# A change to a kernel

A Trainium2 kernel in raw Bass. Each change is traced through the code before it is run; then its result is given, and at the end why.

## The inputs

From the reference program:

~~~python
D_MODEL = 1024
BATCH = 1
SEQ = 1024
DEPTH = 1
DEC_BATCH = 8
DEC_SEQ = 1
PAST_LEN = 8192
PAGE_SIZE = 128
D_MIX = 2 * D_MODEL
D_SSD = D_MIX // 2
SSD_HEAD_DIM = 64
SSD_HEADS = D_SSD // SSD_HEAD_DIM
SSD_STATE = 128
SSD_GROUPS = 2
CONV_K = 4
SSD_CONV_DIM = D_SSD + 2 * SSD_GROUPS * SSD_STATE
D_MLSTM = D_MIX - D_SSD
MLSTM_HEADS = 4
MLSTM_DK = D_MLSTM // MLSTM_HEADS
MLSTM_DV = D_MLSTM // MLSTM_HEADS
CHUNK = 128
PEER_HEADS = 8
PEER_NKEYS = 128
PEER_EXPERTS = PEER_NKEYS * PEER_NKEYS
PEER_DKEY = 256
PEER_TOPK = 16
PEER_BLOCK = 256
ALPHA = (2.0 * DEPTH) ** 0.25
BETA = (8.0 * DEPTH) ** -0.25
LN_EPS = 1e-5
IN_SPLITS = (D_SSD, SSD_CONV_DIM, SSD_HEADS, D_MLSTM, D_MLSTM, D_MLSTM, MLSTM_HEADS, MLSTM_HEADS)
IN_COLS = sum(IN_SPLITS)
kernel_name = 'hybrid_ssd_mlstm_peer_step'
~~~

The reference program's inputs, by name, type and shape:

~~~text
x_prompt: float32 [1, 1024, 1024]
x_sample: float32 [8, 1, 1024]
state_ssd: float32 [1, 8, 16, 64, 128]
state_ssd_conv: float32 [1, 8, 3, 1536]
state_mlstm_c: float32 [1, 8, 4, 256, 256]
state_mlstm_n: float32 [1, 8, 4, 256]
state_mlstm_m: float32 [1, 8, 4]
state_mlstm_conv: float32 [1, 8, 3, 1024]
w_in: float32 [1, 1024, 5656]
conv_ssd_w: float32 [1, 4, 1536]
conv_ssd_b: float32 [1, 1536]
dt_bias: float32 [1, 16]
a_log: float32 [1, 16]
d_skip: float32 [1, 16]
ssd_norm_g: float32 [1, 1024]
conv_m_w: float32 [1, 4, 1024]
conv_m_b: float32 [1, 1024]
w_mq: float32 [1, 4, 256, 256]
w_mk: float32 [1, 4, 256, 256]
b_igate: float32 [1, 4]
b_fgate: float32 [1, 4]
mlstm_norm_g: float32 [1, 4, 256]
w_out: float32 [1, 2048, 1024]
ln1_g: float32 [1, 1024]
ln1_b: float32 [1, 1024]
peer_wq: float32 [1, 1024, 2048]
peer_keys: float32 [1, 8, 2, 128, 128]
peer_u: float32 [1, 16384, 1024]
peer_v: float32 [1, 16384, 1024]
ln2_g: float32 [1, 1024]
ln2_b: float32 [1, 1024]
~~~

## The kernel

This version passes the check below. Parts that the changes do not touch are left out, as marked.

~~~python
import concourse.bass as bass
from concourse import mybir
from concourse.alu_op_type import AluOpType as ALU
from contextlib import ExitStack
import numpy as np
P = 128
D = 1024
KD = D // P
SEQ = 1024
CH = 128
NCH = SEQ // CH
NSMP = 8
# ... lines 13 to 19 left out
PH, NK, TOPK = 8, 128, 16
# ... lines 21 to 26 left out
ALPHA = 2.0 ** 0.25
# ... lines 28 to 31 left out
NB = 4
class Chain:
    def __init__(self, eng, sem, base=0, plain=None):
        self.eng, self.sem, self.base, self.plain, self.n = eng, sem, base, plain, 0
    def link(self, ins):
        ins.then_inc(self.sem, 1)
        self.n += 1
        self.eng.wait_ge(self.sem, self.base + self.n)
# ... lines 40 to 53 left out
def free(eng, sem, value):
    if not isinstance(value, int) or value > 0:
        eng.wait_ge(sem, value)
def build(nc, a, o):
# ... lines 58 to 70 left out
    with top:
        phase_sems = []
        def sem(name):
            phase_sems.append(nc.alloc_semaphore(name=name))
            return phase_sems[-1]
# ... lines 76 to 79 left out
        PB = top.enter_context(nc.psum_tensor("PB", [P, 8, 512], f32))
        ident = top.enter_context(nc.sbuf_tensor("ident", [P, P], f32))
        def two(b):
            return PB[:, b:b + 2, :].rearrange("p a n -> p (a n)")
        with ExitStack() as ctx:
            def sb(name, shape, dt=f32):
                return ctx.enter_context(nc.sbuf_tensor(name, shape, dt))
# ... lines 87 to 386 left out
        s_wo = [nc.alloc_semaphore(name=f"w_out{n}") for n in range(4)]
        with ExitStack() as late:
            wo = late.enter_context(nc.sbuf_tensor("wo", [P, 16, D], f32))
# ... lines 390 to 397 left out
def build_scan(nc, a, o, ctx, sem, PB, ident, two, wo, s_wo, mt0, cht_d, chs_d, tok_d, rows_d, rows_s_d, bc_d, mixt_d):
# ... lines 399 to 401 left out
    V, S, G, T = nc.vector, nc.scalar, nc.gpsimd, nc.tensor
    B = NSMP
    def sb(name, shape, dt=f32):
        return ctx.enter_context(nc.sbuf_tensor(name, shape, dt))
# ... lines 406 to 415 left out
    def wide(ap, n):
        return ap.unsqueeze(2).to_broadcast([ap.shape[0], ap.shape[1], n])
# ... lines 418 to 431 left out
    stt, mv, rs = sb("stt", [P, MH, 6]), sb("mv", [P, MH, 2]), sb("rs", [P, 5])
# ... lines 433 to 461 left out
        V.tensor_tensor_reduce(out=sq[0:r, :], in0=y, in1=y, scale=1.0 / D, scalar=EPS,
                               op0=ALU.mult, op1=ALU.add, accum_out=rs[0:r, 0:1])
# ... lines 464 to 517 left out
    with nc.Block() as block:
# ... lines 519 to 546 left out
                sp.sem_inc(s["passed"], 1)
# ... lines 548 to 597 left out
                pe.sem_inc(s["passed"], 1)
# ... lines 599 to 620 left out
                pe.sem_inc(s["passed"], 1)
# ... lines 622 to 853 left out
        def _(dve):
# ... lines 855 to 943 left out
            dve.wait_ge(s["stored"], 16 * NCH)
            V.memset(mixT[:, :, :], 0.0).then_inc(s["pad"], 1)
def build_peer(nc, a, o, L_):
    f32, f32r, u32 = mybir.dt.float32, mybir.dt.float32r, mybir.dt.uint32
    ACT = mybir.ActivationFunctionType
    X = mybir.AxisListType.X
    PB, ident, two, sem, wo, s_wo = (L_[k] for k in ("PB", "ident", "two", "sem", "wo", "s_wo"))
    mixt_d, wp_d = (L_[k] for k in ("mixt_d", "wp_d"))
    V, S, T = nc.vector, nc.scalar, nc.tensor
    GATHERED, DENSE, SAMPLE = 5, (5, 6, 7), 8
    ORDER = (0, 1, 5, 6, 2, 7, 3, 4, 8)
    PICK = {t: p for p, t in enumerate(ORDER)}
    NP = len(ORDER)
    ND = len(DENSE)
# ... lines 958 to 966 stand in the diff
    def dram(name, shape, dt=f32):
        return nc.dram_tensor(name, shape, dt).ap()
    x1_d = dram("x1all_d", (NPAD, D))
    xt_d = dram("xt_d", (ND, P, KD, CH))
    pk_d = dram("pk_d", (NCH + 1, P, 4, HK))
# ... lines 972 to 994 stand in the diff
        with ExitStack() as first:
            first.enter_context(nc.sbuf_tensor("wo_hold", [P, 16, D], f32))
            wp = first.enter_context(nc.sbuf_tensor("wp", [P, NHC, KD, NK], f32))
        with ExitStack() as second:
            def sb2(name, shape):
                return second.enter_context(nc.sbuf_tensor(name, shape, f32))
# ... lines 1001 to 1004 left out
            it = sb2("it", [P, ND, 3, HK])
            oha, ohb = sb2("oha", [P, 2, 4, P]), sb2("ohb", [P, 2, 4, P])
            sb2("v_hold", [P, 896 + 3 * D + 6 * D])
            xraw = sb2("xraw", [P, KD, TD])
        x1g_b = sb("x1gb", [P, D])[:, :]
# ... lines 1010 to 1022 left out
        x1 = sb("x1", [P, D])
        x1T = sb("x1T", [P, KD, CH])
        gb1, gb2 = sb("gb1", [P, D]), sb("gb2", [P, D])
# ... lines 1026 to 1050 stand in the diff
        ixs = sb("ixs", [P, NSMP], u32)
# ... lines 1052 to 1059 stand in the diff
            "pkl pkt pkc oh gmm gev xdl xdh xdlo ut utc utl g1 hgs ws g2 x1dl tr trc sgel gz go").split()}
        s_wp = [sem(f"w_scores{n}") for n in range(4)]
        s_mt = [sem(f"mixt{n}") for n in range(2)]
        s_u = [sem(f"u_rows{n}") for n in range(NB)]
        s_v = [sem(f"v_rows{n}") for n in range(NB)]
# ... lines 1065 to 1070 stand in the diff
        s_vb = [sem(f"v_block{n}") for n in range(8)]
        s_gb = [sem(f"gates_in{n}") for n in range(2)]
# ... lines 1073 to 1075 left out
        with nc.Block() as block:
            @block.sync
            def _(sp):
# ... lines 1079 to 1083 left out
                def load_x(p):
# ... lines 1085 to 1088 left out
                    sp.dma_start(x1[:, :], a["x_tok"][tok(ORDER[p]), :]).then_inc(s["xr"], 16)
                def wide(dst, name, done):
                    sp.dma_start(dst, a[name].partition_broadcast(P)).then_inc(done, 16)
                def load_x1g(c):
                    sp.wait_ge(s["x1st"], 16 * PICK[c])
                    sp.dma_start(x1g[c], x1_d[tok(c), :]).then_inc(s_xg[(c - 1) % 2], 16)
                def load_gix(c):
# ... lines 1096 to 1101 stand in the diff
                    elif b == 3:
                        sp.wait_ge(s["gmm"], GQ)
                    else:
                        sp.wait_ge(s["ut"], 2 * (b - 3))
                    sp.dma_start(ubd[b % 4], a["peer_u"][b * P:(b + 1) * P, :]).then_inc(s_ub[b % 4], 16)
                def load_v(b):
                    if b < 3:
                        sp.wait_ge(s["sco"], 4 * NP)
# ... lines 1110 to 1115 left out
                    sp.dma_start(vbd[b % 8], a["peer_v"][b * P:(b + 1) * P, :]).then_inc(s_vb[b % 8], 16)
# ... lines 1117 to 1129 left out
                wide(gb1[:, :], "ln1_g", s["gl1"])
                wide(gb2[:, :], "ln1_b", s["gl2"])
                load_mt(1, 0)
                for j in range(NHC):
# ... lines 1134 to 1141 stand in the diff
                for t in range(SD):
                    q, at = background(t)
                    p = q + 1
                    if at == 0 and q + 2 < NP:
# ... lines 1146 to 1206 stand in the diff
                load_g(0)
                load_g(1)
                for b in range(NBLK):
# ... lines 1210 to 1212 left out
                        load_v(b + 7)
                    if b % 8 == 1 and 8 < b < NBLK - 8:
# ... lines 1215 to 1224 stand in the diff
                        sp.wait_ge(s["mixg"], 4 * NP - 3)
                        sp.wait_ge(s["x1st"], 16 * PICK[SAMPLE])
                        for n in range(3):
# ... lines 1228 to 1234 stand in the diff
                for n in range(len(x1s), NSMP):
                    sp.wait_ge(s["dot"], U_SLOTS + n - len(x1s) + 1)
# ... lines 1237 to 1241 left out
            def _(pool):
                nc.gpsimd.iota(iou, [[1, P]], 0, 0).then_inc(s["iou"], 1)
                pool.wait_ge(s["iou"], 1)
                def gather(buf, table, index, done):
# ... lines 1246 to 1258 stand in the diff
                        pool.wait_ge(s_gix[c % 2], 16 * (c // 2 if c % 2 == 0 else (c + 1) // 2))
                    if t == U_SLOTS:
                        pool.wait_ge(s["trc"], 1)
                    if t < U_SLOTS + NSMP:
# ... lines 1263 to 1275 stand in the diff
                            pool.wait_ge(s["xdh"], 1)
                        nc.gpsimd.tensor_tensor(xds[:, 1, 2 * k:2 * k + 2, :], xraw[:, 2 * k:2 * k + 2, :],
                                                xds[:, 0, 2 * k:2 * k + 2, :].bitcast(f32), ALU.subtract).then_inc(s["xdlo"], 1)
                for b in range(NSMP):
                    if b < NB:
                        v_free(U_SLOTS - NB + b)
                    else:
                        pool.wait_ge(s["dot"], U_SLOTS + NSMP)
                    pool.sem_inc(s["passed"], 1)
                    gather((vbf if b < NB else ub)[:, b % NB, :], "peer_v", ixs[:, b:b + 1], s_vs[b])
            @block.vector
            def _(dve):
                ch = Chain(dve, c_p, 0, s["passed"])
                def norm1(p, step):
                    if step == 0:
                        dve.wait_ge(s["mixg"], 4 * p + 1)
                        dve.wait_ge(s["xr"], 16 * (p + 1))
                        V.scalar_tensor_tensor(x1[:, :], x1[:, :], ALPHA, two(2), ALU.mult, ALU.add).then_inc(s["stt"], 1)
                        dve.wait_ge(s["stt"], p + 1)
                    elif step == 1:
                        V.bn_stats(st6[:, 0, :], x1[:, 0:512])
                        ch.link_plain(V.bn_stats(st6[:, 1, :], x1[:, 512:D]))
                    elif step == 2:
                        ch.link(V.bn_aggr(mv[:, :], st6[:, :, :]))
                        V.tensor_scalar(mv[:, 1:2], mv[:, 1:2], EPS, None, ALU.add).then_inc(s["var"], 1)
                    elif step == 3:
# ... lines 1302 to 1316 stand in the diff
                    return ch.n
                def past(n):
                    dve.wait_ge(c_p, n)
                    dve.sem_inc(s["passed"], 1)
# ... lines 1321 to 1338 left out
                def pick(p, part, step):
                    nh = 4 if p else 2
                    h0 = nh * part
                    hs, ls = slice(h0, h0 + nh), slice(2 * h0, 2 * (h0 + nh))
# ... lines 1343 to 1348 left out
                    if step < nh:
                        if step % 2 == 0:
                            dve.wait_ge(s["scc"], 4 * p + (h0 + step) // 2 + 1)
# ... lines 1352 to 1354 left out
                    if step == 0:
                        ch.link(V.tensor_copy(idf[:, ls, :], idx[:, ls, :]))
                        V.tensor_copy(steps1[:, :, 0:1], idx_of[:, :, 0, 0:1])
                        V.tensor_tensor(steps1[:, :, 1:TOPK], idx_of[:, :, 0, 1:TOPK], idx_of[:, :, 0, 0:TOPK - 1], ALU.subtract)
                        for lo, i0, ni, nj in ((0, 0, 2, 16), (32, 2, 2, 8), (48, 4, 4, 4), (64, 8, 8, 2)):
                            last = V.tensor_tensor(sums[:, :, lo:lo + ni * nj].rearrange("p h (x y) -> p h x y", x=ni),
                                                   pairs_of[:, :, 0, i0:i0 + ni].unsqueeze(3).to_broadcast([P, nh, ni, nj]),
                                                   pairs_of[:, :, 1, 0:nj].unsqueeze(2).to_broadcast([P, nh, ni, nj]), ALU.add)
# ... lines 1363 to 1387 stand in the diff
                        ch.link(V.tensor_tensor(q4, q4, by.unsqueeze(2).to_broadcast([P, nh, TOPK, TOPK]), ALU.mult))
                        ch.link(V.tensor_reduce(res[:, n, hs, :].rearrange("p h k -> p (h k)"), eqh, X, ALU.add))
                    else:
# ... lines 1391 to 1404 stand in the diff
                            ch.link(last)
# ... lines 1406 to 1412 stand in the diff
                        ch.link(V.bn_aggr(mv7[:, :], st7[:, :, :]))
                        V.tensor_scalar(mv7[:, 1:2], mv7[:, 1:2], EPS, None, ALU.add).then_inc(s["yvar"], 1)
                    elif step == 5:
# ... lines 1416 to 1444 stand in the diff
                    j = b // 8
                    if b % 8 == 0:
# ... lines 1447 to 1451 left out
                def u_low(b, x):
                    dve.wait_ge(s["utc"], 2 * b + x + 1)
                    V.tensor_tensor(uts[:, b % 2, 1, 4 * x:4 * x + 4, :].rearrange("p k e -> p (k e)"), PB[:, 7, :],
                                    uts[:, b % 2, 0, 4 * x:4 * x + 4, :].rearrange("p k e -> p (k e)").bitcast(f32), ALU.subtract).then_inc(s["utl"], 1)
                dve.wait_ge(s["iou"], 1)
# ... lines 1457 to 1462 stand in the diff
                for step in range(6):
                    norm1(0, step)
                dve.wait_ge(s["x1"], 1)
                V.tensor_copy(x1g_a[:, :], x1[:, :]).then_inc(s["x1c"], 1)
                dve.wait_ge(s["x1c"], 1)
                for step in range(8):
                    pick(0, 0, step)
# ... lines 1470 to 1477 stand in the diff
                        if block_slot(b) == t:
                            u_low(b + 1, 1)
                    if t < U_SLOTS + NSMP:
                        dve.wait_ge(s_u[t % NB], 16 * (t // NB + 1))
                        if t < U_SLOTS:
                            if t % CH == 0 and c:
                                dve.wait_ge(s_xg[(c - 1) % 2], 16 * ((c + 1) // 2))
                            by, into = x1g[c], hid[:, h % 2, k:k + 1]
                        else:
                            b = t - U_SLOTS
                            dve.wait_ge(s_xs[b % len(x1s)], 16 * (b // len(x1s) + 1))
# ... lines 1489 to 1503 stand in the diff
                        n = ACC0[t]
# ... lines 1505 to 1524 stand in the diff
                    for step in range(24):
                        if 1 + step * 21 // 23 == t:
                            pick(0, 1 + step // 8, step % 8)
                    if 1 <= q < NP:
                        for step in range(22):
# ... lines 1530 to 1537 left out
                    if t == 316:
# ... lines 1539 to 1541 left out
                        dve.wait_ge(s["sco"], 4 * NP)
# ... lines 1543 to 1578 left out
                V.tensor_scalar(mv[0:r, 1:2], mv[0:r, 1:2], EPS, None, ALU.add).then_inc(s["yvar"], 1)
# ... lines 1580 to 1582 left out
                V.scalar_tensor_tensor(x1[0:r, :], x1[0:r, :], mv[0:r, 1:2], gb2[0:r, :], ALU.mult, ALU.add).then_inc(s["y"], 1)
            @block.scalar
            def _(act):
# ... lines 1586 to 1590 left out
                def root1(p):
                    act.wait_ge(s["var"], p + 1)
                    S.activation(mv[:, 1:2], mv[:, 1:2], ACT.Sqrt).then_inc(s["sq"], 1)
# ... lines 1594 to 1596 left out
                def evac_x1(p):
# ... lines 1598 to 1601 left out
                    S.copy(x1T[:, :, :].rearrange("p k t -> p (k t)"), two(6)).then_inc(s["x1tc"], 1)
                def exp(p, part):
# ... lines 1604 to 1610 stand in the diff
                        act.dma_start(o["y"][tok(r), :], acc[r]).then_inc(s["stored"], 16)
                    else:
                        act.dma_start(o["y"][tok(r), :], x1d[:, r - GATHERED, :]).then_inc(s["stored"], 16)
                def evac_gates(q):
# ... lines 1615 to 1618 left out
                    t0 = (q % 8) * 4
# ... lines 1620 to 1638 left out
                evac_scores(0, 0)
                evac_scores(0, 1)
# ... lines 1641 to 1657 stand in the diff
                    if q + 1 < NP:
                        if at == (4 if q else 11):
                            root1(q + 1)
                        if at == (12 if q else 16):
                            act.wait_ge(s["x1"], q + 2)
                            act.dma_start(x1_d[tok(ORDER[q + 1]), :], x1[:, :]).then_inc(s["x1st"], 16)
                        if at == (14 if q else 17):
                            evac_x1(q + 1)
                        if at == 16 and ORDER[q + 1] in DENSE:
                            act.wait_ge(s["x1tc"], q + 2)
                            act.dma_start(xt_d[DENSE.index(ORDER[q + 1])], x1T[:, :, :]).then_inc(s["xtst"], 16)
# ... lines 1669 to 1720 left out
            def _(pe):
# ... lines 1722 to 1734 left out
                    pe.sem_inc(s["passed"], 1)
# ... lines 1736 to 1754 left out
                    pe.sem_inc(s["passed"], 1)
# ... lines 1756 to 1770 left out
                def block_v(b):
                    if b == 0:
                        pe.wait_ge(s["ysum"], 3)
# ... lines 1774 to 1789 left out
                    mix(1, j)
                for i in range(16, 32):
# ... lines 1792 to 1808 stand in the diff
                                mix(2, j)
                        if t == 16:
# ... lines 1811 to 1826 left out
                    if t in (243, 244, 245):
                        d = t - 243
                        if d == 0:
                            pe.wait_ge(s["stt"], NP)
# ... lines 1831 to 1833 left out
                        pe.sem_inc(s["passed"], 1)
# ... lines 1835 to 1850 left out
                        pe.sem_inc(s["passed"], 1)
# ... lines 1852 to 1876 left out
def kernel(x_prompt, x_sample, state_ssd, state_ssd_conv, state_mlstm_c, state_mlstm_n, state_mlstm_m,
# ... lines 1878 to 1890 left out
    row = np.zeros((D, P), w.dtype)
# ... lines 1892 to 1946 left out
~~~

## The check

Each version is built for the chip and then run in the instruction-level simulator with its race detector on. The run must end, and the outputs must be finite and agree with the reference within bounds. A version can fail by a data race, a semaphore race, a deadlock, NaN or inf, wrong values, a read of memory that it has not written, or a refusal by the build. The simulator fills memory that was never written with NaN and refuses most reads of bytes that still belong to an earlier tile. The race detector takes semaphore waits and drains, with what follows from them, as order. Queue order serves between TensorE's matmuls and transposes, except in the row-tile case below; on another engine it does not order a compute instruction's write after an earlier compute instruction's read, whatever the distance. It also counts as data races, when nothing orders them, two engines on one PSUM bank and 32-partition quadrant, reads included; two matmuls from different row tiles of one tiling mode into one bank and quadrant; and two Pool instructions in which different Q7 cores both read or both write the same 16 partitions, the cores being counted from each operand's start partition. A wait on an engine's compute instruction covers its earlier compute instructions. Most reads of SBUF or PSUM bytes last written under another tensor's name are refused, padding included.

## Change 1, to the kernel above

~~~diff
--- before.py
+++ after.py
@@ -958,9 +958,9 @@
     TD = ND * CH
     HK = PH * TOPK
     U_SLOTS = GATHERED * CH
-    LAG = TOPK
+    LAG, LAG_PE, SD = TOPK, TOPK + 4, 320
+    PE_ROWS = SD - LAG_PE
     SLOTS = U_SLOTS + LAG
-    SD = 320
     NBLK = NE // P
     GQ = TD // 4
     NG32 = TD // 32
@@ -972,23 +972,26 @@
     gd_d = dram("gd_d", (NG32, P, NBLK * 32))
     def background(s):
         return (0, s) if s < 24 else ((s + 12) // 36, (s + 12) % 36)
-    def by_pe(v):
-        s = v + LAG
-        if s >= SD:
-            return False
-        return not (s % 16 in (3, 8, 13) and (s < 144 or 168 <= s < 272 or 296 <= s))
-    n_pe = [0]
-    for v in range(U_SLOTS):
-        n_pe.append(n_pe[-1] + by_pe(v))
-    n_ax = [v - n_pe[v] for v in range(U_SLOTS + 1)]
+    def v_rows(t):
+        if t < LAG_PE:
+            return ()
+        if t < SD:
+            return (t - LAG_PE,)
+        if t < SD + LAG_PE - LAG:
+            v = PE_ROWS + 2 * (t - SD)
+            return (v, v + 1)
+        return (t - LAG,)
+    def by_dve(v):
+        return max(0, v - PE_ROWS)
     def parts_before(p):
         return 2 * p + 2 if p else 0
     def quad_slot(q):
         return 246 + q * 72 // GQ
     def block_slot(b):
         return SD + 1 + b * 13 // 5
-    NORM2 = (144, 272, 400, 528)
-    ACC0 = {2: 0, 164: 1, 292: 2, 390: 3, 440: 4}
+    SUMS = (CH + LAG_PE, 2 * CH + LAG_PE)
+    NORM2 = (258, 278, 400, 528)
+    ACC0 = {302: 2, 390: 3, 440: 4}
     with ExitStack() as ctx:
         def sb(name, shape, dt=f32):
             return ctx.enter_context(nc.sbuf_tensor(name, shape, dt))
@@ -1026,25 +1029,25 @@
         vals = sb("vals", [P, NHC, TOPK])
         idx = sb("idx", [P, NHC, TOPK], u32)
         idf = idx[:, :, :].bitcast(f32)
-        topv = sb("topv", [P, PH, TOPK])
         pos = sb("pos", [P, PH, TOPK], u32)
-        pa = sb("pa", [P, 2, PH, TOPK], u32)
-        paf = pa[:, :, :, :].bitcast(f32)
+        pa = sb("pa", [P, PH, TOPK], u32)
+        paf = (pos[:, :, :].bitcast(f32), pa[:, :, :].bitcast(f32))
         iof = sb("iof", [P, P])
         iou = work[:, 0:P].bitcast(mybir.dt.int32)
         starts = sb("starts", [P, TOPK])
         io = iof[:, 0:TOPK]
         ones4 = sb("ones4", [P, TOPK], u32)
         res = sb("res", [P, 4, PH, TOPK])
-        res_ix = res[:, 3, :, :].bitcast(u32)
+        topv = res[:, 0, :, :]
+        res_ix = res[:, 3, :, :].rearrange("p h k -> p (h k)").bitcast(u32)
         exf = sb("exf", [P, PH, TOPK])
-        gt = sb("gt", [P, PH, TOPK])
         sg = sb("sg", [P, PH])
         st6, mv = sb("st6", [P, 2, 6]), sb("mv1", [P, 2])
         ub, vbf = sb("ub", [P, NB, D]), sb("vbf", [P, NB, D])
         gix = [sb(f"gix{n}", [P, 2, PH, TOPK]) for n in range(2)]
-        hid, wg = sb("hid", [P, 2, TOPK]), sb("wg", [P, 2, TOPK])
-        dg = sb("dg", [P, 2, P])
+        gixv = [sb(f"gixv{n}", [P, HK], u32)[:, :] for n in range(2)]
+        hid, wg, wgv = sb("hid", [P, 2, TOPK]), sb("wg", [P, 2, TOPK]), sb("wgv", [P, 2, TOPK])
+        dg, fold = sb("dg", [P, 2, 2, 64]), sb("fold", [P, 64])
         x1g_a, acc_a = sb("x1g", [P, D]), sb("acc", [P, D])
         st7, mv7 = sb("st7", [P, 2, 6]), sb("mv7", [P, 2])
         mvd = sb("mvd", [P, ND, 2])
@@ -1052,8 +1055,13 @@
         ggs, hids = sb("ggs", [P, NSMP]), sb("hids", [P, NSMP])
         acc_b = x1T[:, :, :].rearrange("p k t -> p (k t)")
         x1s = (work[:, 0:D], work[:, D:2 * D], mt[:, :, :, :].rearrange("p a j t -> p (a j t)"), x1g_a[:, :], acc_b)
-        x1g = (x1g_a[:, :], x1g_a[:, :], x1g_b, x1g_a[:, :], x1g_b)
-        acc = (acc_a[:, :], acc_a[:, :], acc_a[:, :], acc_b, acc_a[:, :])
+        x1g = (x1g_a[:, :], acc_a[:, :], x1g_b, x1g_a[:, :], x1g_b)
+        acc = (x1g_a[:, :], acc_a[:, :], acc_a[:, :], acc_b, acc_a[:, :])
+        gixu = [g[:, 1, :, :].rearrange("p h k -> p (h k)").bitcast(u32) for g in gix]
+        def gates_of(p):
+            return res[:, 2, :, :] if p else gix[0][:, 0, :, :]
+        def pair_major(row):
+            return row.rearrange("p (a h m) -> p h m a", a=2, h=PH)
         s = {n: sem("pk_" + n) for n in (
             "xr gl1 gl2 mixg stt var sq mulg x1 x1c x1st x1t x1tc xtst sco scc hf top0 exp0 pick pkst "
             "iota iou passed ix0 dot gelu gate diag pv ax acc0 ysum yvar ysq ymul y stored "
@@ -1065,6 +1073,8 @@
         s_vs = [sem(f"smp_v{n}") for n in range(NSMP)]
         s_xs = [sem(f"smp_x{n}") for n in range(len(x1s))]
         s_gix = [sem(f"picks{n}") for n in range(2)]
+        s_gixv = [sem(f"v_picks{n}") for n in range(2)]
+        s_wgv = [sem(f"v_gates{n}") for n in range(2)]
         s_xg = [sem(f"x1g{n}") for n in range(2)]
         s_gst = [sem(f"gates_out{n}") for n in range(2)]
         s_ub = [sem(f"u_block{n}") for n in range(4)]
@@ -1096,6 +1106,27 @@
                     sp.wait_ge(s["pkst"], 16 * PICK[c])
                     sp.dma_start(gix[c % 2][:, :, :, :],
                                  pk_d[c, :, 2:4, :].rearrange("p a (h k) -> p a h k", h=PH)).then_inc(s_gix[c % 2], 16)
+                def load_first_gixv(part):
+                    sp.wait_ge(s["ix0"], part + 1)
+                    for e in range(2):
+                        for g in range(2):
+                            sp.dma_start(gixv[0][64 * e:64 * e + 64, 64 * g + 16 * part:64 * g + 16 * part + 16],
+                                         gixu[0][64 * g:64 * g + 64, 64 * e + 16 * part:64 * e + 16 * part + 16]).then_inc(s_gixv[0], 16)
+                def load_gixv(c):
+                    sp.wait_ge(s["pkst"], 16 * PICK[c])
+                    if c == 2:
+                        sp.wait_ge(s["pv"], CH // 2)
+                    for e in range(2):
+                        for g in range(2):
+                            sp.dma_start(gixv[c % 2][64 * e:64 * e + 64, 64 * g:64 * g + 64],
+                                         pk_d[c, 64 * g:64 * g + 64, 3, 64 * e:64 * e + 64].bitcast(u32)).then_inc(s_gixv[c % 2], 16)
+                def turn_gates(hv):
+                    sp.wait_ge(s["gate"], hv + 1)
+                    free(sp, s["diag"], 8 * (hv - 1))
+                    for e in range(2):
+                        for g in range(2):
+                            sp.dma_start(wgv[64 * e:64 * e + 64, hv % 2, 8 * g:8 * g + 8],
+                                         wg[64 * g:64 * g + 64, hv % 2, 8 * e:8 * e + 8]).then_inc(s_wgv[hv % 2], 16)
                 def load_u(b):
                     if b < 3:
                         sp.wait_ge(s["pkt"], ND)
@@ -1134,8 +1165,6 @@
                     load_wp(j)
                 load_mt(1, 1)
                 load_x(1)
-                sp.wait_ge(s["x1"], 1)
-                wide(gb2[:, :], "ln2_g", s["gl2"])
                 load_mt(1, 2)
                 load_mt(1, 3)
                 load_mt(2, 0)
@@ -1146,61 +1175,50 @@
                         load_mt(q + 2, 1)
                     if at == 6 and q + 2 < NP:
                         load_mt(q + 2, 2)
-                    if at == 8 and p < NP:
-                        sp.wait_ge(s["mulg"], p + 1)
-                        wide(gb1[:, :], "ln1_b", s["gl1"])
                     if at == 10 and q + 2 < NP:
                         load_mt(q + 2, 3)
-                    if at == 12 and p + 1 < NP:
-                        sp.wait_ge(s["x1"], p + 1)
-                        wide(gb1[:, :], "ln1_g", s["gl1"])
                     if at == 15 and p + 1 < NP:
                         load_x(p + 1)
                     if (t == 22 or at == 32) and q + 3 < NP:
                         load_mt(q + 3, 0)
+                    if t in (1, 8, 15, 23):
+                        load_first_gixv(t // 7)
                     if t == 64:
                         load_gix(1)
-                    if t == 128:
-                        sp.wait_ge(s["dot"], CH)
-                        sp.wait_ge(s["acc0"], 1)
+                        load_gixv(1)
                         load_x1g(1)
-                    if t == 152:
-                        sp.wait_ge(s["ymul"], 1)
-                        wide(gb2[:, :], "ln2_b", s["gl2"])
-                    if t == 157:
-                        sp.wait_ge(s["y"], 1)
-                        wide(gb2[:, :], "ln2_g", s["gl2"])
                     if t == 172:
                         sp.wait_ge(s["ysum"], 1)
                         load_gix(2)
+                        load_gixv(2)
                     if t == 242:
                         sp.wait_ge(s["mixg"], 4 * NP - 3)
                         for d in range(ND):
                             sp.wait_ge(s["pkst"], 16 * PICK[DENSE[d]])
                             sp.dma_start(pkd[:, d, :, :], pk_d[DENSE[d], :, 0:3, :]).then_inc(s["pkl"], 16)
                         load_x1g(2)
-                    if t == 256:
-                        sp.wait_ge(s["dot"], 2 * CH)
-                        sp.wait_ge(s["acc0"], 2)
-                        load_x1g(3)
+                    if t == 254:
+                        sp.wait_ge(s["x1"], NP)
+                        wide(gb1[:, :], "ln2_g", s["gl1"])
+                        wide(gb2[:, :], "ln2_b", s["gl2"])
                     if t == 274:
                         sp.wait_ge(s["sco"], 4 * NP)
                         for d in range(ND):
                             sp.wait_ge(s["xtst"], 16 * (d + 1))
                             sp.dma_start(xraw[:, :, d * CH:(d + 1) * CH], xt_d[d]).then_inc(s["xdl"], 16)
-                        sp.wait_ge(s["x1"], NP)
-                        wide(gb1[:, :], "ln2_g", s["gl1"])
-                    if t == 280:
-                        sp.wait_ge(s["ymul"], 2)
-                        wide(gb2[:, :], "ln2_b", s["gl2"])
                     if t == 286:
                         sp.wait_ge(s["ysum"], 2)
                         load_gix(3)
+                    if t >= TOPK and t % TOPK == 0 and t // TOPK <= (PE_ROWS + TOPK - 1) // TOPK:
+                        turn_gates(t // TOPK - 1)
                     if t == 300:
                         for b in range(3):
                             load_u(b)
                         for b in range(3):
                             load_v(b)
+                    if t == 304:
+                        sp.wait_ge(s["stored"], 16)
+                        load_x1g(3)
                 load_u(3)
                 for b in range(3, 7):
                     load_v(b)
@@ -1215,10 +1233,10 @@
                         load_g(b // 8 + 1)
                     if block_slot(b) <= 386 < block_slot(b + 1):
                         sp.wait_ge(s["dot"], 3 * CH)
-                        sp.wait_ge(s["acc0"], 3)
+                        sp.wait_ge(s["acc0"], 1)
                         load_x1g(4)
                     if block_slot(b) <= 408 < block_slot(b + 1):
-                        sp.wait_ge(s["ax"], n_ax[3 * CH])
+                        sp.wait_ge(s["ax"], by_dve(3 * CH))
                         load_gix(4)
                     if block_slot(b) <= 420 < block_slot(b + 1):
                         sp.wait_ge(s["pick"], NP - 1)
@@ -1228,7 +1246,7 @@
                             load_xs(n)
                     if block_slot(b) <= 560 < block_slot(b + 1):
                         sp.wait_ge(s["dot"], 4 * CH)
-                        sp.wait_ge(s["acc0"], 4)
+                        sp.wait_ge(s["acc0"], 3)
                         load_xs(3)
                         sp.wait_ge(s["stored"], 16 * 4)
                         load_xs(4)
@@ -1246,13 +1264,23 @@
                     pool.indirect_dma_start(out=buf, out_offset=None, in_=a[table],
                                             in_offset=bass.IndirectOffsetOnAxis(ap=index, axis=0)).then_inc(done, 16)
                 def v_free(v):
-                    if v >= 0 and by_pe(v):
-                        pool.wait_ge(s["pv"], n_pe[v + 1])
+                    if 0 <= v < PE_ROWS:
+                        pool.wait_ge(s["pv"], v // 2 + 1)
                     elif v >= 0:
-                        pool.wait_ge(s["ax"], n_ax[v + 1])
+                        pool.wait_ge(s["ax"], by_dve(v + 1))
+                def gather_v(v):
+                    n, h, k = v // CH % 2, v % CH // TOPK, v % TOPK
+                    m, e = k // 2, k % 2
+                    if v < CH and v % 32 == 0:
+                        pool.wait_ge(s_gixv[0], 64 * (v // 32 + 1))
+                    elif v % CH == 0 and v < PE_ROWS:
+                        pool.wait_ge(s_gixv[n], 64 * (1 if n else 5))
+                    v_free(v - NB)
+                    pool.sem_inc(s["passed"], 1)
+                    at = 64 * e + 8 * h + m
+                    gather(vbf[:, v % NB, :], "peer_v", (gixv if v < PE_ROWS else gixu)[n][:, at:at + 1], s_v[v % NB])
                 for t in range(SLOTS):
                     c, h, k = t // CH, t % CH // TOPK, t % TOPK
-                    v = t - LAG
                     if t < CH and t % 32 == 0:
                         pool.wait_ge(s["ix0"], t // 32 + 1)
                     if 0 < c < GATHERED and t % CH == 0:
@@ -1263,13 +1291,12 @@
                         free(pool, s["dot"], t - 3)
                     pool.sem_inc(s["passed"], 1)
                     if t < U_SLOTS:
-                        gather(ub[:, t % NB, :], "peer_u", gix[c % 2][:, 1, h, k:k + 1].bitcast(u32), s_u[t % NB])
+                        at = 64 * (k % 2) + 8 * h + k // 2
+                        gather(ub[:, t % NB, :], "peer_u", gixu[c % 2][:, at:at + 1], s_u[t % NB])
                     elif t < U_SLOTS + NSMP:
                         gather(ub[:, t % NB, :], "peer_u", ixs[:, t - U_SLOTS:t - U_SLOTS + 1], s_u[t % NB])
-                    if v >= 0:
-                        v_free(v - NB)
-                        pool.sem_inc(s["passed"], 1)
-                        gather(vbf[:, v % NB, :], "peer_v", gix[v // CH % 2][:, 1, v % CH // TOPK, k:k + 1].bitcast(u32), s_v[v % NB])
+                    for v in v_rows(t):
+                        gather_v(v)
                     if t in (290, 292, 294, 296):
                         k = (t - 290) // 2
                         if k == 0:
@@ -1302,15 +1329,12 @@
                         dve.wait_ge(s["sq"], p + 1)
                         ch.link(V.reciprocal(mv[:, 1:2], mv[:, 1:2]))
                     elif step == 4:
-                        dve.wait_ge(s["gl1"], 16 * max(1, 2 * p - 1))
+                        dve.wait_ge(s["gl1"], 16)
                         V.scalar_tensor_tensor(x1[:, :], x1[:, :], mv[:, 0:1], gb1[:, :], ALU.subtract, ALU.mult).then_inc(s["mulg"], 1)
                         dve.wait_ge(s["mulg"], p + 1)
                     else:
-                        if p == 0:
-                            dve.wait_ge(s["gl2"], 16)
-                        else:
-                            dve.wait_ge(s["gl1"], 32 * p)
-                        V.scalar_tensor_tensor(x1[:, :], x1[:, :], mv[:, 1:2], (gb1 if p else gb2)[:, :], ALU.mult, ALU.add).then_inc(s["x1"], 1)
+                        dve.wait_ge(s["gl2"], 16)
+                        V.scalar_tensor_tensor(x1[:, :], x1[:, :], mv[:, 1:2], gb2[:, :], ALU.mult, ALU.add).then_inc(s["x1"], 1)
                 def mark(ins):
                     ins.then_inc(c_p, 1)
                     ch.n += 1
@@ -1363,25 +1387,25 @@
                         past(mark(last))
                         return
                     step -= 1
+                    if (part, step) == (0, 0) and p >= 2:
+                        dve.wait_ge(s["pkst"], 16 * (p - 1))
                     if step < nh // 2:
                         past(top16([(sums[:, n, :], topv[:, h0 + n, :], pos[:, h0 + n, :]) for n in (2 * step, 2 * step + 1)]))
                         return
                     step -= nh // 2
+                    gt = gates_of(p)[:, hs, :]
                     if step == 0:
-                        V.tensor_tensor(gt[:, hs, :], topv[:, hs, :], topv[:, hs, 0:1].to_broadcast([P, nh, TOPK]), ALU.subtract).then_inc(s["top0"], 1)
-                        n = mark(V.tensor_scalar(pa[:, 1, hs, :], pos[:, hs, :], 4, None, ALU.logical_shift_right))
-                        V.tensor_copy(paf[:, 0, hs, :], pos[:, hs, :])
-                        past(n)
-                        ch.link(V.tensor_scalar(pa[:, 1, hs, :], pa[:, 1, hs, :], 1, 1, ALU.max, ALU.subtract))
-                        ch.link(V.tensor_tensor(pa[:, 1, hs, :], ones4[:, :].unsqueeze(1).to_broadcast([P, nh, TOPK]), pa[:, 1, hs, :], ALU.logical_shift_right))
-                        ch.link(V.tensor_tensor(pa[:, 1, hs, :], pos[:, hs, :], pa[:, 1, hs, :], ALU.bitwise_and))
-                        ch.link(V.tensor_copy(paf[:, 1, hs, :], pa[:, 1, hs, :]))
+                        V.tensor_tensor(gt, topv[:, hs, :], topv[:, hs, 0:1].to_broadcast([P, nh, TOPK]), ALU.subtract).then_inc(s["top0"], 1)
+                        ch.link(V.tensor_scalar(pa[:, hs, :], pos[:, hs, :], 4, None, ALU.logical_shift_right))
+                        ch.link(V.tensor_scalar(pa[:, hs, :], pa[:, hs, :], 1, 1, ALU.max, ALU.subtract))
+                        ch.link(V.tensor_tensor(pa[:, hs, :], ones4[:, :].unsqueeze(1).to_broadcast([P, nh, TOPK]), pa[:, hs, :], ALU.logical_shift_right))
+                        ch.link(V.tensor_tensor(pa[:, hs, :], pos[:, hs, :], pa[:, hs, :], ALU.bitwise_and))
+                        V.tensor_copy(paf[0][:, hs, :], pos[:, hs, :])
+                        ch.link(V.tensor_copy(paf[1][:, hs, :], pa[:, hs, :]))
                     elif step < 3:
                         n = step - 1
-                        if (part, n) == (0, 0) and p >= 2:
-                            dve.wait_ge(s["pkst"], 16 * (p - 1))
                         eqh = here.rearrange("p (g k) -> p g k", k=TOPK)
-                        ch.link(V.tensor_tensor(eqh, paf[:, n, hs, :].rearrange("p h k -> p (h k)").unsqueeze(2).to_broadcast([P, nh * TOPK, TOPK]),
+                        ch.link(V.tensor_tensor(eqh, paf[n][:, hs, :].rearrange("p h k -> p (h k)").unsqueeze(2).to_broadcast([P, nh * TOPK, TOPK]),
                                                 (io if n else starts[:, :]).unsqueeze(1).to_broadcast([P, nh * TOPK, TOPK]), ALU.is_equal if n else ALU.is_ge))
                         q4 = eqh.rearrange("p (h k) x -> p h k x", h=nh)
                         by = idx_of[:, :, 1, :] if n else steps1[:, :, :]
@@ -1391,14 +1415,13 @@
                         V.scalar_tensor_tensor(exf[:, hs, :], res[:, 0, hs, :], float(NK), res[:, 1, hs, :], ALU.mult, ALU.add).then_inc(s["hf"], 1)
                         dve.wait_ge(s["hf"], count)
                         if p == 0:
-                            V.tensor_copy(gix[0][:, 1, hs, :].bitcast(u32), exf[:, hs, :]).then_inc(s["ix0"], 1)
+                            V.tensor_copy(pair_major(gixu[0])[:, hs, :, :], exf[:, hs, :].rearrange("p h (m a) -> p h m a", a=2)).then_inc(s["ix0"], 1)
                         else:
-                            V.tensor_copy(res_ix[:, hs, :], exf[:, hs, :])
+                            V.tensor_copy(pair_major(res_ix)[:, hs, :, :], exf[:, hs, :].rearrange("p h (m a) -> p h m a", a=2))
                         dve.wait_ge(s["exp0"], count)
-                        ch.link(V.tensor_reduce(sg[:, hs], gt[:, hs, :], X, ALU.add))
+                        ch.link(V.tensor_reduce(sg[:, hs], gt, X, ALU.add))
                         ch.link(V.reciprocal(sg[:, hs], sg[:, hs]))
-                        gate_to = gix[0][:, 0, hs, :] if p == 0 else res[:, 2, hs, :]
-                        last = V.tensor_tensor(gate_to, gt[:, hs, :], sg[:, hs].unsqueeze(2).to_broadcast([P, nh, TOPK]), ALU.mult)
+                        last = V.tensor_tensor(gt, gt, sg[:, hs].unsqueeze(2).to_broadcast([P, nh, TOPK]), ALU.mult)
                         if p and part:
                             last.then_inc(s["pick"], 1)
                         else:
@@ -1406,7 +1429,7 @@
                 def norm2(r, step):
                     y = acc[r]
                     if step == 1:
-                        dve.wait_ge(s["ax"], n_ax[(r + 1) * CH])
+                        free(dve, s["ax"], by_dve((r + 1) * CH))
                         V.bn_stats(st7[:, 0, :], y[:, 0:512])
                         ch.link_plain(V.bn_stats(st7[:, 1, :], y[:, 512:D]))
                     elif step == 2:
@@ -1416,29 +1439,26 @@
                         dve.wait_ge(s["ysq"], r + 1)
                         ch.link(V.reciprocal(mv7[:, 1:2], mv7[:, 1:2]))
                     elif step == 7:
-                        if r < 2:
-                            dve.wait_ge(s["gl2"], 32 * (r + 1))
-                        elif r == 2:
-                            dve.wait_ge(s["gl1"], 32 * NP - 16)
-                        V.scalar_tensor_tensor(y, y, mv7[:, 0:1], (gb2 if r < 2 else gb1)[:, :], ALU.subtract, ALU.mult).then_inc(s["ymul"], 1)
+                        dve.wait_ge(s["gl1"], 32)
+                        V.scalar_tensor_tensor(y, y, mv7[:, 0:1], gb1[:, :], ALU.subtract, ALU.mult).then_inc(s["ymul"], 1)
                         dve.wait_ge(s["ymul"], r + 1)
                     elif step == 12:
-                        if r < 2:
-                            dve.wait_ge(s["gl2"], 32 * (r + 1) + 16)
+                        dve.wait_ge(s["gl2"], 32)
                         V.scalar_tensor_tensor(y, y, mv7[:, 1:2], gb2[:, :], ALU.mult, ALU.add).then_inc(s["y"], 1)
                 def add_sums(r):
-                    last_v = min((r + 1) * CH, SD - LAG)
-                    dve.wait_ge(s["pv"], n_pe[last_v])
-                    free(dve, s["ax"], n_ax[last_v])
-                    V.tensor_tensor(acc[r], acc[r], two(0), ALU.add).then_inc(s["ysum"], 1)
+                    dve.wait_ge(s["pv"], min((r + 1) * CH, PE_ROWS) // 2)
+                    if r < 2:
+                        V.scalar_tensor_tensor(acc[r], x1g[r], ALPHA, two(0), ALU.mult, ALU.add).then_inc(s["ysum"], 1)
+                    else:
+                        V.tensor_tensor(acc[r], acc[r], two(0), ALU.add).then_inc(s["ysum"], 1)
                     dve.wait_ge(s["ysum"], r + 1)
                 def one_hots(q):
                     d, t0 = 4 * q // CH, 4 * q % CH
                     dve.wait_ge(s["pkc"], d + 1)
                     free(dve, s["gmm"], q - 1)
                     for x in range(4):
-                        V.scalar_tensor_tensor(oha[:, q % 2, x, :], iof[:, :], it[:, d, 0, t0 + x:t0 + x + 1],
-                                               it[:, d, 2, t0 + x:t0 + x + 1].to_broadcast([P, P]), ALU.is_equal, ALU.mult)
+                        V.tensor_scalar(oha[:, q % 2, x, :], iof[:, :], it[:, d, 0, t0 + x:t0 + x + 1],
+                                        it[:, d, 2, t0 + x:t0 + x + 1], ALU.is_equal, ALU.mult)
                     V.tensor_tensor(ohb[:, q % 2, :, :], iof[:, :].unsqueeze(1).to_broadcast([P, 4, P]),
                                     it[:, d, 1, t0:t0 + 4].unsqueeze(2).to_broadcast([P, 4, P]), ALU.is_equal).then_inc(s["oh"], 1)
                 def gated(b):
@@ -1457,6 +1477,7 @@
                 V.tensor_copy(iof[:, :], iou).then_inc(s["iota"], 1)
                 dve.wait_ge(s["iota"], 1)
                 V.memset(ones4[:, :], TOPK - 1)
+                V.tensor_tensor(fold[:, :], ident[:, 0:64], ident[:, 64:128], ALU.add)
                 for n, first_of in enumerate((0, 16, 32, 40, 48, 52, 56, 60, 64, 66, 68, 70, 72, 74, 76, 78)):
                     last = V.memset(starts[:, n:n + 1], float(first_of))
                 ch.link(last)
@@ -1470,8 +1491,6 @@
                 for t in range(SLOTS):
                     c, h, k = t // CH, t % CH // TOPK, t % TOPK
                     q, at = background(t)
-                    v = t - LAG
-                    hv, kv = v // TOPK, v % TOPK
                     if t == SD:
                         u_low(0, 0)
                     for b in range(NBLK - 1):
@@ -1489,15 +1508,18 @@
                             by, into = x1s[b % len(x1s)], hids[:, b:b + 1]
                         V.tensor_tensor_reduce(out=ub[:, t % NB, :], in0=ub[:, t % NB, :], in1=by, scale=1.0, scalar=0.0,
                                                op0=ALU.mult, op1=ALU.add, accum_out=into).then_inc(s["dot"], 1)
-                    if t % TOPK == 0 and v >= 0:
+                    if t % TOPK == 0 and t >= TOPK:
+                        hv = t // TOPK - 1
                         dve.wait_ge(s["gelu"], hv + 1)
-                        free(dve, s["diag"], n_pe[max(v - TOPK, 0)])
-                        if hv % PH == 0 and v:
-                            dve.wait_ge(s_gix[v // CH % 2], 16 * ((v // CH + 1) // 2))
-                        V.tensor_tensor(wg[:, hv % 2, :], hid[:, hv % 2, :], gix[v // CH % 2][:, 0, hv % PH, :], ALU.mult).then_inc(s["gate"], 1)
+                        if 2 <= hv <= (PE_ROWS - 1) // TOPK + 2:
+                            dve.wait_ge(s_wgv[hv % 2], 64 * (hv // 2))
+                        if hv % PH == 0 and hv:
+                            dve.wait_ge(s_gix[hv // PH % 2], 16 * ((hv // PH + 1) // 2))
+                        V.tensor_tensor(wg[:, hv % 2, :].rearrange("p (a m) -> p m a", a=2), hid[:, hv % 2, :].rearrange("p (m a) -> p m a", a=2),
+                                        gix[hv // PH % 2][:, 0, hv % PH, :].rearrange("p (m a) -> p m a", a=2), ALU.mult).then_inc(s["gate"], 1)
                         dve.wait_ge(s["gate"], hv + 1)
-                    if t in (NORM2[0], NORM2[1]):
-                        add_sums(NORM2.index(t))
+                    if t in SUMS:
+                        add_sums(SUMS.index(t))
                     if t == SD:
                         add_sums(2)
                     if t in ACC0:
@@ -1505,20 +1527,21 @@
                         if n == 3:
                             dve.wait_ge(s["sco"], 4 * NP)
                             dve.wait_ge(s["xtst"], 16 * ND)
-                        if n in (1, 2, 4):
-                            dve.wait_ge(s["stored"], 16 * {1: 1, 2: 2, 4: 3}[n])
-                        if n:
-                            dve.wait_ge(s_xg[(n - 1) % 2], 16 * ((n + 1) // 2))
+                        if n in (2, 4):
+                            dve.wait_ge(s["stored"], 16 * {2: 2, 4: 3}[n])
+                        dve.wait_ge(s_xg[(n - 1) % 2], 16 * ((n + 1) // 2))
                         V.tensor_scalar(acc[n], x1g[n], ALPHA, None, ALU.mult).then_inc(s["acc0"], 1)
-                        dve.wait_ge(s["acc0"], n + 1)
+                        dve.wait_ge(s["acc0"], n - 1)
                     for b in range(NBLK):
                         if block_slot(b) + 1 == t:
                             gated(b)
-                    if v >= 0 and not by_pe(v):
-                        dve.wait_ge(s_v[v % NB], 16 * (v // NB + 1))
-                        free(dve, s["ax"], n_ax[v])
-                        y = acc[v // CH]
-                        V.scalar_tensor_tensor(y, vbf[:, v % NB, :], wg[:, hv % 2, kv:kv + 1], y, ALU.mult, ALU.add).then_inc(s["ax"], 1)
+                    for v in v_rows(t):
+                        if v >= PE_ROWS:
+                            hv, col = v // TOPK, TOPK // 2 * (v % 2) + v % TOPK // 2
+                            dve.wait_ge(s_v[v % NB], 16 * (v // NB + 1))
+                            free(dve, s["ax"], by_dve(v))
+                            y = acc[v // CH]
+                            V.scalar_tensor_tensor(y, vbf[:, v % NB, :], wg[:, hv % 2, col:col + 1], y, ALU.mult, ALU.add).then_inc(s["ax"], 1)
                     for r in range(len(NORM2)):
                         if 1 <= t - NORM2[r] <= 12:
                             norm2(r, t - NORM2[r])
@@ -1604,7 +1627,7 @@
                     nh = 4 if p else 2
                     hs = slice(nh * part, nh * part + nh)
                     act.wait_ge(s["top0"], parts_before(p) + part + 1)
-                    S.activation(gt[:, hs, :], gt[:, hs, :], ACT.Exp).then_inc(s["exp0"], 1)
+                    S.activation(gates_of(p)[:, hs, :], gates_of(p)[:, hs, :], ACT.Exp).then_inc(s["exp0"], 1)
                 def store_y(r):
                     act.wait_ge(s["y"], r + 1)
                     if r < GATHERED:
@@ -1641,17 +1664,18 @@
                 exp(0, 0)
                 for t in range(SLOTS):
                     q, at = background(t)
-                    v = t - LAG
-                    hv, kv = v // TOPK, v % TOPK
                     if q and at == 0 and q < NP:
                         evac_scores(q, 2)
                         evac_scores(q, 3)
-                    if v >= 0 and by_pe(v):
-                        n = n_pe[v]
-                        if kv == 0:
-                            act.wait_ge(s["gate"], hv + 1)
-                        free(act, s["pv"], n - 1)
-                        S.activation(dg[:, n % 2, :], ident[:, :], ACT.Copy, scale=wg[:, hv % 2, kv:kv + 1]).then_inc(s["diag"], 1)
+                    for v in v_rows(t):
+                        if v < PE_ROWS and v % 2 == 0:
+                            n, hv, m = v // 2, v // TOPK, v % TOPK // 2
+                            if m == 0:
+                                act.wait_ge(s_wgv[hv % 2], 64 * (hv // 2 + 1))
+                            free(act, s["pv"], n - 1)
+                            for g in range(2):
+                                last = S.activation(dg[:, n % 2, g, :], fold[:, :], ACT.Copy, scale=wgv[:, hv % 2, 8 * g + m:8 * g + m + 1])
+                            last.then_inc(s["diag"], 1)
                     if q >= 2 and at == 0 and q <= NP:
                         act.wait_ge(s["pick"], q - 1)
                         act.dma_start(pk_d[ORDER[q - 1]].rearrange("p a (h k) -> p a h k", h=PH), res[:, :, :, :]).then_inc(s["pkst"], 16)
@@ -1792,17 +1816,19 @@
                     score(0, i)
                 for t in range(SD):
                     q, at = background(t)
-                    v = t - LAG
-                    if v >= 0 and by_pe(v):
-                        c, n = v // CH, n_pe[v]
-                        pe.wait_ge(s["diag"], n + 1)
-                        pe.wait_ge(s_v[v % NB], 16 * (v // NB + 1))
-                        if v % CH == 0:
-                            free(pe, s["ysum"], c)
-                        for x in range(2):
-                            last = T.matmul(PB[:, x, :], dg[:, n % 2, :], vbf[:, v % NB, x * 512:(x + 1) * 512],
-                                            start=v % CH == 0, stop=n_pe[v + 1] == n_pe[min((c + 1) * CH, SD - LAG)])
-                        last.then_inc(s["pv"], 1)
+                    for v in v_rows(t):
+                        if v < PE_ROWS and v % 2:
+                            c, n, v0 = v // CH, v // 2, v - 1
+                            pe.wait_ge(s["diag"], n + 1)
+                            pe.wait_ge(s_v[v0 % NB], 16 * (v0 // NB + 1))
+                            pe.wait_ge(s_v[v % NB], 16 * (v // NB + 1))
+                            if v0 % CH == 0:
+                                free(pe, s["ysum"], c)
+                            for x in range(2):
+                                for g in range(2):
+                                    last = T.matmul(PB[64 * g:64 * g + 64, x, :], dg[:, n % 2, g, :], vbf[:, (v0 + g) % NB, x * 512:(x + 1) * 512],
+                                                    start=v0 % CH == 0, stop=v + 1 == min((c + 1) * CH, PE_ROWS), tile_position=(0, 64 * g))
+                            last.then_inc(s["pv"], 1)
                     if q == 0:
                         for j in range(16):
                             if 9 + j * 13 // 15 == t:
~~~

### Trace

1. Hunks in order.
   - Constants: `LAG_PE` = 20, `PE_ROWS` = 300; `v_rows`, `by_dve`, `SUMS` = (148, 276), new `NORM2` and `ACC0`.
   - Tiles: `topv` aliases `res[:,0]`, `paf[0]` aliases `pos`, the gates are built in `gix[0]` or `res[:,2]`. New tiles are `gixv`, `wgv`, `fold`; `dg` becomes [P,2,2,64]; `acc[0]` is `x1g_a` and `x1g[1]` is `acc_a`.
   - Semaphores: `s_gixv`, `s_wgv`.
   - SP: `load_first_gixv`, `load_gixv`, `turn_gates`; LayerNorm weights reloaded once, at t=254.
   - Pool: `gather_v`. DVE: one gamma/beta wait, pair-major indices, new `add_sums`, one-hots by `tensor_scalar`. ACT: two half diagonals. PE: column-tiled matmuls into banks 0 and 1.

2. Row schedule. t=20 gives v=0 and t=319 gives v=299. t=320..323 give the pairs 300..307, t=324 gives 308, and t=655 gives 639. Each row occurs once. `by_dve(640)` = 340 equals the rows left to DVE, and 300 is even, so no pair is split.

3. Does the pair algebra hold? `gixv[64e+i, 64g+8h+m]` takes token 64g+i, pick 2m+e. Row v of parity e uses column `64*e+8*h+m`, so its buffer holds tokens 64e+i with both picks. `wgv[64e+i, 8g+m]` is the weight of token 64g+i for pick e. `fold` is one at rows j and 64+j of column j. The matmul into partitions 64g..64g+63 therefore sums both picks. Values agree.

4. PSUM. The two column tiles write quadrants 0-1 and 2-3. The Trainium skill's PSUM page says `first_mm` clears only the bank in the quadrants written, so the second start does not clear the first group. Both use row tile 0. `add_sums` waits `pv` at 64, 128 and 150, and PE waits `ysum` before reuse.

5. Operands and space. K=128, M=64, N=512 fits one bank. `pair_major` gives three free dimensions, equal on both sides. Bytes per partition: +1024 (`gixv`) +128 +256 −1536 (`topv`, half of `pa`, `gt`), slightly smaller.

6. Aliases in `pick`. `topv` in `res[:,0]` is read when the gates are formed and is overwritten only after later links. The `pkst` wait moved ahead of the first `top16` that writes `topv`; for p=2 it asks 16, the store of pick 1. `tensor_copy(paf[0]...)` is in place, after the link behind the last other read of `pos`. Dense rows 0..2 keep head-major order. The sample's transposes are left out, so whether they take `exf` or row 3 is not visible.

7. `wgv` reuse. `turn_gates(hv)` waits `diag` at 8(hv−1), that is, ACT has finished hv−2. ACT waits 64(hv//2+1) before those diagonals, so increments of hv+2 cannot join the wait for hv. DVE's overwrite of `wg` waits 64(hv//2), through hv=20: ten even turns give 640. This closes in both directions.

8. `x1g_a` and `acc_a`. At t=148 `add_sums(0)` writes `x1g_a` in place. `pv`≥64 follows gate 8, which follows gelu and dot 128, so the reads are finished. `acc_a` has no earlier printed user when `load_x1g(1)` fills it.

9. Is `stored`≥16 at SP t=304 open to a mixture of stores 0 and 1, both possibly in flight? `turn_gates(18)` runs first in that iteration and waits gate 19. DVE issues gate 19 at t=304, behind its own wait `stored`≥32 at t=302. Both stores have landed; closed.

10. LayerNorm weights. SP waits `x1`≥9 before overwriting `gb1` and `gb2`. ACT's matching point is t=252, and `norm2(0)` first needs them at t=265. `gl1` and `gl2` run 16 then 32, and every printed wait fits. Hidden waits on those two names, if there are any, cannot be checked.

11. Does the same care cover `s_gixv[0]`? `load_first_gixv(part)` issues four DMAs, 64 counts, at SP t = 1, 8, 15, 23, each call behind only `sp.wait_ge(s["ix0"], part + 1)`. DVE raises `ix0` for parts 1, 2 and 3 at t = 7, 14 and 22, with no wait on part 0's DMAs. No visible SP wait between t=1 and t=8 involves `s_gixv` or anything derived from it. Pool's v=0 gather comes at its t=20.

12. Pool then executes `pool.wait_ge(s_gixv[0], 64 * (v // 32 + 1))` with v=0, so ≥64. By its `dot` wait (≥17), DVE has reached t=16 and `ix0` is at least 3. Parts 0, 1 and 2 may all be issued, twelve DMAs on one semaphore. A count of 64 can be 60 from part 0 plus 4 from part 1. The Trainium skill's DMA page states that completion is not FIFO per issuing engine and that two in-flight DMAs sharing a semaphore can satisfy a wait before the earlier has landed.

13. Can another edge supply the order? Consumption of part 0 by Pool, through `s_v`, `pv` or `diag`, comes after this very wait. SP's `turn_gates(0)` at t=16 follows the issue of parts 1 and 2. No printed line orders part 1's increments after part 0's completion. The waits at 128 (v=32) and 192 (v=64) also ask for partial totals. 256, the total of the four parts, is unambiguous because `load_gixv(2)` waits `pv`≥64, and 320 is the total of all that `s_gixv[0]` gets.

14. Other progress. SP part waits at t = 1, 8, 15, 23 follow DVE's t = before the loop, 7, 14, 22. `turn_gates` needs a gate at the same t, and ACT needs its result four slots later. `load_gix(1)` at 64 needs the `pkst` that ACT issues at t=60. `load_gixv(2)` needs `pkst` 64, issued at 168. No cycle appears.

15. Weighing. Arithmetic, space, PSUM and slot reuse hold in the printed lines. The fault found is that Pool's first `s_gixv[0]` wait can be met by increments of different parts. It is met at v=0, before any V gather, and exists whatever the run's timing. The forecast is a semaphore race. The residual doubt is whether the detector treats DMAs issued by one engine as finishing in order, and what the hidden sample code reads.

Verdict before the run: it fails with a semaphore race (chance of passing: 27 in 100).

### Result

The version failed with a semaphore race.

~~~text
SemaphoreRace: Pool (I-7113) waits for semaphore $193 v_picks0 >= 64, which can be met by SP (I-6185) (incremented it to 16), SP (I-6186) (incremented it to 32), SP (I-6187) (incremented it to 48), SP (I-6188) (incremented it to 64) and also by SP (I-6192) (incremented it to 80), SP (I-6193) (incremented it to 96), SP (I-6194) (incremented it to 112), SP (I-6195) (incremented it to 128): on hardware the wait may pass after either.
~~~

## Trying a fix

Steps 11 to 13 found it: Pool's I-7113 is the 64 wait on `v_picks0`; I-6185 to I-6188 are part 0, I-6192 to I-6195 part 1. Each part must await its predecessor's completion. Step 9's `stored` wait of 16, with store 1 also possible, gets the full 32.

~~~diff
--- before.py
+++ after.py
@@ -1109,4 +1109,5 @@
                 def load_first_gixv(part):
                     sp.wait_ge(s["ix0"], part + 1)
+                    free(sp, s_gixv[0], 64 * part)
                     for e in range(2):
                         for g in range(2):
@@ -1218,5 +1219,5 @@
                             load_v(b)
                     if t == 304:
-                        sp.wait_ge(s["stored"], 16)
+                        sp.wait_ge(s["stored"], 16 * 2)
                         load_x1g(3)
                 load_u(3)
~~~

Every increment of a part now follows the full count of the part before, so Pool's waits at 64, 128 and 192 have one meaning. SP's new waits depend only on DMAs already issued, so no cycle arises. The 32 wait asks what DVE already required before gate 19. The remaining risk is a fault that the first one hid, in the left-out sample code or the aliased tiles. Chance of passing: 72 in 100.

The patched version passed the check.

The run confirms that the patched version passes, which was not tried on a chip. Waiting for `64 * part` cures the race and gives up the overlap between the four parts' transfers. The sentence that each part must await its predecessor's completion is too strict: a semaphore for each part would also give each wait one meaning (not run). The `stored` hunk was not tested alone, and the message does not name that semaphore. By step 9 both stores have landed before SP reaches the line, so raising 16 to 32 adds no order there.

## Why change 1 failed

The rule comes from the Trainium skill's DMA page: completion is not FIFO per issuing engine, so DMAs in flight on one semaphore can fill a wait before the earlier has landed. Before the change the V gathers of rows 0 to 127 took their indices from `gix[0]`, which DVE wrote and `ix0` guarded. By that rule a chip could gather `peer_v` rows with `gixv[0]` columns that have not landed (not run).

The trace in hindsight. Steps 11 to 13 decided it, and the recount holds: the last of eight steps of `pick` falls at t = 7, 14 and 22, the `dot` wait at Pool's t = 20 is 17, and each part adds 4 × 16 = 64. Part 2's overlap was not reported, but follows from the same lines; the patch removes it too. The doubt whether the detector orders DMAs of one engine is settled: it did not order these. Step 6 and the closing doubt rested on left-out sample code, step 10 on whether left-out lines wait on `gl1` or `gl2`; the failure settles neither, though the patched version passed the check with both unchanged.

To carry over. When a change splits a load into parts that add to one DMA semaphore and a consumer waits for partial totals, check that the increments a wait does not count are ordered after that wait or after the increments it counts, or give each part its own semaphore, since the issuing queue gives no completion order.
